# A change to a kernel

A Trainium2 kernel in Tile. Each change is traced through the code before it is run; then its result is given, and at the end why.

## The inputs

From the reference program:

~~~python
D_MODEL = 1024
BATCH = 1
SEQ = 1024
DEPTH = 2
N_A_LAYERS = DEPTH // 2
N_B_LAYERS = DEPTH - N_A_LAYERS
RET_HEADS = 4
RET_QK_DIM = 256
RET_V_DIM = 512
RET_WIDTH = RET_HEADS * RET_V_DIM
RET_QK_WIDTH = RET_HEADS * RET_QK_DIM
RET_CHUNK = 128
ROPE_BASE = 10000.0
SB_HEADS = 8
SB_QK_DIM = 128
SB_V_DIM = 256
SB_QK_WIDTH = SB_HEADS * SB_QK_DIM
SB_WIDTH = SB_HEADS * SB_V_DIM
SB_BLOCK = 128
EPS = 1e-6
kernel_name = "yoco_retention_stickbreaking_hybrid"
_drawn_inputs = setup_inputs
def setup_inputs(seed: int = 0) -> dict:
    key = jax.random.key(seed)
    ks = jax.random.split(key, 12)
    d = D_MODEL
    ret_in_cols = 2 * RET_QK_WIDTH + 2 * RET_WIDTH
    sb_in_cols = SB_QK_WIDTH + SB_WIDTH
    kv_cols = SB_QK_WIDTH + SB_WIDTH
    def gain(k, shape):
        return 1.0 + 0.02 * jax.random.normal(k, shape, jnp.float32)
    def dense(k, shape, fan_in):
        return jax.random.normal(k, shape, jnp.float32) * (fan_in ** -0.5)
    return {
        "x": jax.random.normal(ks[0], (BATCH, SEQ, d), jnp.float32),
        "ret_norm_pre": gain(ks[1], (N_A_LAYERS, d)),
        "ret_w_in": dense(ks[2], (N_A_LAYERS, d, ret_in_cols), d),
        "ret_w_out": dense(ks[3], (N_A_LAYERS, RET_WIDTH, d), RET_WIDTH),
        "ret_norm_post": gain(ks[4], (N_A_LAYERS, d)),
        "kv_norm": gain(ks[5], (d,)),
        "w_kv": dense(ks[6], (d, kv_cols), d),
        "sb_norm_pre": gain(ks[7], (N_B_LAYERS, d)),
        "sb_w_in": dense(ks[8], (N_B_LAYERS, d, sb_in_cols), d),
        "sb_w_out": dense(ks[9], (N_B_LAYERS, SB_WIDTH, d), SB_WIDTH),
        "sb_norm_post": gain(ks[10], (N_B_LAYERS, d)),
    }
def setup_inputs(seed=0):
    import zlib
    import numpy as np
    out = dict(_drawn_inputs(seed))
    spreads = {}
    factors = {'ret_norm_post': 3.309, 'kv_norm': 4.223, 'sb_norm_pre': 4.375, 'sb_norm_post': 5.052}
    for name, (base, spread) in spreads.items():
        noise = np.random.default_rng([zlib.crc32(name.encode()), seed]).standard_normal(out[name].shape)
        drawn = base * np.exp(spread * noise) if base else spread * noise
        out[name] = __import__('jax').numpy.asarray(drawn.astype(out[name].dtype))
    for name, factor in factors.items():
        out[name] = (out[name] * factor).astype(out[name].dtype)
    return out
~~~

## The kernel

This version passes the check below. Parts that the changes do not touch are left out, as marked.

~~~python
import math
from contextlib import ExitStack
import numpy as np
import concourse.bass as bass
import concourse.tile as tile
from concourse import mybir
from concourse._compat import with_exitstack
F32 = mybir.dt.float32
F32R = mybir.dt.float32r
AF = mybir.ActivationFunctionType
ALU = mybir.AluOpType
D = 1024
SEQ = 1024
HT = 512
NH = 4
QK = 256
VD = 512
NPAIR = 4
# ... lines 19 to 21 left out
LEAD = 2
QSCALE = 1.0 / math.sqrt(128.0)
G_PRE, G_POST, G_KV, G_SB, G_SBPOST = range(5)
# ... lines 25 to 37 left out
    def __init__(self, pool, shape, dt, name, tag=None, bufs=None, psum=False, dram=False):
        self.pool, self.shape, self.dt, self.name, self.tag, self.bufs = pool, list(shape), dt, name, tag, bufs
        self.psum, self.dram = psum, dram
        self.real, self.log, self.users, self.left = None, [], 0, 0
        self.at = None
        n = math.prod(self.shape[1:])
        self.grain = 64 if n > 64 else 1
        self.view = View(self, (), np.arange(n, dtype=np.int32).reshape([1] + self.shape[1:]))
    def ap(self):
        if self.real is None:
            kw = dict(tag=self.tag, bufs=self.bufs) if self.bufs else {}
            self.real = self.pool.tile(self.shape, self.dt, name=self.name, **kw)
        return self.real
class View:
    def __init__(self, tile, chain, cells):
        self.tile, self.chain, self.cells = tile, chain, cells
# ... lines 54 to 89 left out
    def ap(self):
        x = self.tile.ap()
        for name, a, kw in self.chain:
            x = x[a[0]] if name == "__getitem__" else getattr(x, name)(*a, **kw)
        return x
# ... lines 95 to 112 left out
    def __init__(self, nc):
        self.nc, self.ops, self.last_weights, self.placed = nc, [], None, set()
        for e, name in enumerate(ENGINES):
            setattr(self, name, Engine(self, e, name))
    def tile(self, pool, shape, dt, name, tag=None, **kw):
        t = Tile(pool, shape, dt, name, tag=tag, **kw)
        if tag is None or tag not in self.placed:
            self.placed.add(tag)
            t.ap()
        return t.view
    def add(self, engine, method, args, kw):
        o = Op()
        o.i, o.engine, o.method, o.args, o.kw = len(self.ops), engine, method, args, kw
# ... lines 126 to 150 left out
        small = sum(1 for x in ins[1:] if x.size() <= 4 < n)
# ... lines 152 to 197 left out
    def __init__(self, rec, e, name):
        self._rec, self._e, self._name = rec, e, name
    def __getattr__(self, method):
        return lambda *a, **kw: self._rec.add(self._e, method, a, kw)
def in_turn_of_buffers(ops):
# ... lines 203 to 206 left out
    live, placed, put, waiting = {}, [None] * len(ops), [], []
# ... lines 208 to 237 left out
class Plan:
# ... lines 239 to 255 left out
        for seq in self.turn.values():
# ... lines 257 to 263 left out
        late = [0.0] * len(self.ops)
# ... lines 265 to 273 left out
    def run(self, late, look=True):
# ... lines 275 to 286 left out
        ahead = {tag: list(seq) for tag, seq in self.turn.items()}
        left = {t: len(u) for t, u in self.users.items()}
        last = dict.fromkeys(self.users, 0.0)
# ... lines 290 to 293 left out
        order = []
# ... lines 295 to 387 left out
    def best(self, rounds=3):
# ... lines 389 to 395 left out
        for _ in range(rounds):
            late = self.limits(when, t + 9000.0)
            order, start, end = self.run(late)
# ... lines 399 to 406 left out
def trunk(ctx, tc, xT, wts, gains, trig, ident_in, cols, grow_in, out):
    nc = rec = Recorder(tc.nc)
    sb = ctx.enter_context(tc.tile_pool(name="sb", bufs=1))
    ps = ctx.enter_context(tc.tile_pool(name="ps", bufs=1, space=bass.MemoryType.PSUM))
    dr = ctx.enter_context(tc.tile_pool(name="dr", bufs=1, space=bass.MemoryType.DRAM))
    BUFS = dict(b=28, f=25, w=7, small=24, col=8, ma=2, mb=2, z=2, o=2)
    GROUP = dict(xh="b", v="b", A="b", AT="b", S="b", ko="b", sgn="b", sc0="b", sc1="b", sc2="f", sc3="f", raw="b", wraw="f", f2="f",
                 sg="f", vo="f", tab="f", acc="f", qk="w", oT="w", whl="w", op="w", on="w")
    cnt = [0]
    def S(tag, shape, dt=F32):
        cnt[0] += 1
        group = GROUP.get(tag, tag)
        return rec.tile(sb, [128] + list(shape), dt, f"{tag}{cnt[0]}", tag=group, bufs=BUFS[group])
    def PS(tag):
        cnt[0] += 1
        return rec.tile(ps, [128, 512], F32, f"p{tag}{cnt[0]}", tag=tag, bufs=BUFS[tag], psum=True)
    def DRAM(name, dt):
        return rec.tile(dr, [128, 1024], dt, name, dram=True)
# ... lines 425 to 428 left out
    def dma(dst, src, eng=nc.sync):
        eng.dma_start(dst.bitcast(F32), src.bitcast(F32))
    V, A_, G, MM = nc.vector, nc.scalar, nc.gpsimd, nc.tensor.matmul
# ... lines 432 to 441 left out
    onesr = rec.tile(sb, [128, 128], F32R, "onesr")
    ones = rec.tile(sb, [128, 128], F32, "ones")
    V.memset(ones[:], 1.0)
    V.tensor_copy(onesr[:], ones[:])
    rouse = PS("z")
    for _ in range(8):
        MM(rouse[:].rearrange("p (a b) -> p a b", a=4), onesr[:], onesr[:].unsqueeze(1).broadcast_to([128, 4, 128]), start=True, stop=True)
    banks4 = ("ma", "ma", "mb", "mb")
    def late_constants():
        dma(ident[:], ident_in)
        dma(cc[:], cols)
        V.tensor_scalar(ncc[:], cc[:, 0:16], -1.0, None, ALU.mult)
# ... lines 454 to 468 stand in the diff
        MM(p, lh, rl, start=False, stop=False, **kw)
        MM(p, ll, rh, start=False, stop=stop, **kw)
    class Chunks(list):
        def __init__(self, chunks, pre=None):
            super().__init__(chunks)
            self.pre = pre
        def __getitem__(self, i):
            x = super().__getitem__(i)
            return Chunks(x, None if i.start else self.pre) if isinstance(i, slice) else x
        def __add__(self, other):
            turn = self[-2]
            def both():
                other.pre()
                turn()
            return Chunks(list(self)[:-2] + [both, self[-1]] + list(other), self.pre)
    def ahead(n, make):
        box = {}
        def get(u):
            if u < n and u not in box:
# ... lines 488 to 603 stand in the diff
            if nxt and nxt.pre and i == len(main) - 2:
                nxt.pre()
            m()
            for k, (steps, lead, tail) in enumerate(sides):
                n = len(main) - lead - tail
                upto = min(len(steps), len(steps) * max(0, i + 1 - lead) // n)
                while done[k] < upto:
                    steps[done[k]]()
                    done[k] += 1
    def sumsq(acc, src, c, eng):
        if not acc:
            acc.append(S("acc", [512]))
            A_.activation(acc[0][:], src, AF.Square)
        else:
            t = S("f2", [512])
            A_.activation(t[:], src, AF.Square)
            eng.tensor_tensor(acc[0][:], acc[0][:], t[:], ALU.add)
    def rstd_col(acc):
        p = PS("z")
        for b in range(4):
            MM(p[:, b:b + 1], acc[:, 128 * b:128 * b + 128], ones[:, 0:1], start=True, stop=True)
        ms = S("small", [4])
        V.tensor_scalar(ms[:], p[:, 0:4], 1.0 / D, EPS, ALU.mult, ALU.add)
        col = S("col", [4])
        G.tensor_tensor(col[:], ms[:], mhalf[:, 0:4], ALU.pow)
        return col
    def diag(col):
        d = hl("sgn")
        for b in range(4):
            n = slice(128 * b, 128 * b + 128)
            V.tensor_scalar(d[:, 0, n], ident[:], col[:, b:b + 1], None, ALU.mult)
            V.scalar_tensor_tensor(d[:, 1, n], ident[:], col[:, b:b + 1], f32(d[:, 0, n]), ALU.mult, ALU.subtract)
        return d
# ... lines 637 to 649 left out
    def keep_row(d):
        p = PS("z")
        for l in range(2):
            MM(p[:], onesr[:], d[:, l, :], start=l == 0, stop=l == 1)
        row = S("acc", [512])
        A_.activation(row[:], p[:], AF.Copy)
        return row
    def split(dst, src, scale=None):
        if scale is None:
            A_.activation(dst[0], src, AF.Copy)
            V.tensor_tensor(dst[1], src, f32(dst[0]), ALU.subtract)
        else:
            A_.activation(dst[0], src, AF.Copy, scale=scale)
            V.scalar_tensor_tensor(dst[1], src, scale, f32(dst[0]), ALU.mult, ALU.subtract)
# ... lines 664 to 670 stand in the diff
    aqk_d = [[[rec.tile(dr, [128, 512], F32, f"aqk{t}{h}{n}", dram=True) for n in range(4)] for h in range(NH)] for t in range(2)]
# ... lines 672 to 677 stand in the diff
    def a_prep():
        X = Ctx()
        X.op = {n: [None] * 4 for n in range(1, 8)}
        X.u = {7: [None] * 4, 2: [None] * 4}
        X.raw = [[None] * 4, [None] * 4]
        X.acc, X.col, X.d, X.row = [None, None], [None, None], [None, None], [None, None]
        X.cos, X.sin, X.big = [None, None], [None, None], {}
        def tables():
            for t in range(2):
                X.cos[t], X.sin[t] = S("tab", [512]), S("tab", [512])
                dma(X.cos[t][:], trig[0, :, HT * t:HT * t + HT])
                dma(X.sin[t][:], trig[1, :, HT * t:HT * t + HT])
        def hi_lo(x, src, scale=None):
# ... lines 691 to 695 left out
        def load(t, i, parts=(1, 0)):
            if X.raw[t][i] is None:
                X.raw[t][i] = S("S", [2, 512])
            raw = X.raw[t][i]
            for c in parts:
                k = 128 * (i + 4 * c)
                for o, w in ((0, 128), (128, 384)) if t and i == 0 and c else ((0, 512),):
                    dma(raw[:, c, o:o + w], xT[k:k + 128, HT * t + o:HT * t + o + w])
# ... lines 704 to 729 left out
        def col(t):
# ... lines 731 to 733 left out
        def row(t):
            X.row[t] = keep_row(X.d[t])
# ... lines 736 to 768 left out
        X.load, X.unnormed, X.squares, X.tables = load, unnormed, squares, tables
        X.stat = [[lambda f=f, t=t: f(t) for f in (col, dia, row)] for t in range(2)]
        X.late = [lambda f=f, i=i: f(i) for f in (op56, op34, op27) for i in range(4)]
        X.op1 = [lambda i=i: op1(i) for i in range(4)]
        return X
    def rope(x1, x2, cos, sin):
        t1, t2, t3, t4 = [S("f2", [512]) for _ in range(4)]
# ... lines 776 to 782 left out
    class AHead:
        def __init__(self, t, h):
            self.t, self.h = t, h
# ... lines 786 to 803 left out
        def scores(self):
# ... lines 805 to 816 left out
            def score(jb):
# ... lines 818 to 824 left out
                G.affine_select(s[:, :, 0:128], f32(s[:, :, 0:128]), [[0, 2], [1, 128]], ALU.is_ge, 0.0,
                                base=0, channel_multiplier=-1)
# ... lines 827 to 830 left out
        def mix(self):
# ... lines 832 to 857 left out
            def o(ib):
# ... lines 859 to 863 left out
                blocks = range(ib + 1) if self.t or ib < 3 else (3,)
# ... lines 865 to 883 left out
            late = []
# ... lines 885 to 891 left out
            def first():
# ... lines 893 to 901 left out
        def gate(self):
            box = {}
            def step(ib):
# ... lines 905 to 907 left out
                V.tensor_tensor(on, on, self.sg[ib][:], ALU.mult)
                pt = PS("z")
                il = slice(128 * ib, 128 * ib + 128)
                for e in range(4):
                    nc.tensor.transpose(pt[:, 128 * e:128 * e + 128], on[:, 128 * e:128 * e + 128], ident[:])
                A_.activation(o[:, :, il], pt[:].rearrange("p (e n) -> p e n", e=4), AF.Copy)
                if ib == 3:
# ... lines 915 to 923 stand in the diff
        def pieces(self, x):
            return x[:, 0, :], x[:, 1, :]
        def weights(self, n, i):
            def load(j, half):
                raw = S("raw", [1024])
                dma(raw[:], wts[self.base + 8 * j + 4 * half + i])
                return raw
            def plus(a, b):
                V.tensor_tensor(a[:], a[:], b[:], ALU.add)
                return a
            w = S("whl", [2, 1024], F32R)
            if n in (1, 2, 4):
                a = load(*{1: (0, 0), 2: (0, 1), 4: (1, 1)}[n])
            elif n == 7:
                a = plus(load(1, 0), load(0, 0))
            elif n == 6:
                a = self.s[i]
            elif n == 5:
                a = self.s[i] = plus(load(1, 0), load(1, 1))
            else:
                a = plus(self.s[i], load(0, 0))
                a = plus(load(0, 1), a)
            split(self.pieces(w), a[:])
            return w
# ... lines 948 to 954 stand in the diff
                a = load(*{1: (1, 0), 2: (1, 1), 3: (0, 1)}[n])
            elif n in (5, 7):
                a, b = (load(1, 0), load(0, 0)) if n == 5 else (load(0, 1), load(0, 0))
                V.tensor_tensor(a[:], a[:], b[:], ALU.subtract)
                if n == 5:
                    self.x[i] = a
            else:
                a, b = self.x[i], load(0, 1) if n == 6 else load(1, 1)
# ... lines 963 to 970 stand in the diff
                k[n, b] = S("f2", [512])
                A_.activation(k[n, b][:], p[:], AF.Copy)
            elif n == 6:
                u, y = S("f2", [512]), self.y(0, 0, b)
                V.tensor_tensor(u[:], p[:], k[1, b][:], ALU.add)
                V.tensor_tensor(y, u[:], k[3, b][:], ALU.add)
                k[6, b] = u
                self.put(0, 0, b, y)
            elif n == 7:
                u, y = k[6, b], self.y(0, 1, b)
                V.tensor_tensor(u[:], p[:], u[:], ALU.add)
                V.scalar_tensor_tensor(y, u[:], -1.0, k[5, b][:], ALU.mult, ALU.subtract)
                self.put(0, 1, b, y)
            elif n == 4:
                y = self.y(1, 1, b)
                V.scalar_tensor_tensor(y, p[:], -1.0, k[6, b][:], ALU.mult, ALU.subtract)
                self.put(1, 1, b, y)
            else:
# ... lines 989 to 998 stand in the diff
                self.get(at)
                self.get(at + 1)
                if i == 0 and n != 3:
                    self.banks[n] = [PS(tag) for tag in banks4]
            w, x = self.get(at)
            banks = self.banks[5 if n == 3 else n]
# ... lines 1005 to 1011 stand in the diff
        def chunks(self, *which):
            first = self.units.index((which[0], 0))
            return Chunks([lambda n=n, i=i, kk=kk: self.chunk(n, i, kk) for n in which for i in range(4) for kk in range(2)],
                          lambda: self.get(first))
    def a_post(t, acc, hold):
        box = {}
        def stat1():
            box["col"] = rstd_col(acc[0])
        def stat2():
            box["d"] = short_row(box["col"]) if t else diag(box["col"])
        def row():
            box["rows"] = psum_row(box["d"]) if t else keep_row(box["d"])
            box["acc"] = S("acc", [512])
        def load(k):
            y, raw = box[k] = hold[k % 4][:, k // 4], S("tab", [512])
            dma(raw[:], xT[128 * k:128 * k + 128, HT * t:HT * t + HT])
        def add(k):
            c2, c = divmod(k, 2)
            y, raw = box[k]
            V.scalar_tensor_tensor(y[:], y[:], gcol(G_POST, k), box["rows"][:], ALU.mult, ALU.mult)
            V.tensor_tensor(y[:], y[:], raw[:], ALU.add)
            dma(h_d[t][c2][:, 512 * c:512 * c + 512], y[:])
# ... lines 1034 to 1039 left out
                V.tensor_tensor(box["acc"][:], box["acc"][:], raw[:], ALU.add)
# ... lines 1041 to 1043 left out
    def in_turn(n, lead, load, add, square=None):
# ... lines 1045 to 1056 left out
    def pair(k):
        if k % 3 == 2:
            return S("tab", [512]), S("tab", [512])
        x = S("S", [2, 512])
        return x[:, 0], x[:, 1]
    def c_stats(t):
        box = {}
        def dia():
            box["d"] = short_row(colh[t]) if t else diag(colh[t])
        def row():
            rowh[t] = psum_row(box["d"]) if t else keep_row(box["d"])
        return [dia, row]
    def h_rows(t, i, hold):
        raw = hold[t][i]
        V.tensor_tensor(raw[:], raw[:], rowh[t][:].unsqueeze(1).broadcast_to([128, 2, 512]), ALU.mult)
        return raw
    def c_prep(hold):
        X = Ctx()
        X.op = {n: [None] * 4 for n in range(1, 8)}
        X.raw = [None] * 4
        X.big = {}
# ... lines 1078 to 1086 left out
        def early(i, c):
# ... lines 1088 to 1090 left out
        def rows(i):
            a, b = X.raw[i], h_rows(1, i, hold)
            t6 = S("f2", [512])
            V.tensor_tensor(a[:, 0], a[:, 0], b[:, 0], ALU.subtract)
            V.scalar_tensor_tensor(t6[:], a[:, 0], -1.0, b[:, 1], ALU.mult, ALU.subtract)
            V.scalar_tensor_tensor(a[:, 1], t6[:], -1.0, a[:, 1], ALU.mult, ALU.subtract)
            hi_lo(6, i, t6[:])
            X.raw[i] = a, b
# ... lines 1099 to 1108 left out
        return X, [lambda i=i: early(i, 1) for i in range(4)], [lambda i=i: early(i, 0) for i in range(4)], \
            [lambda f=f, i=i: f(i) for f in (rows, fives, sevens, rest) for i in range(4)]
    class Group:
        def __init__(self, base, kind, gain, X, banks, order, early=(), keep=True, alone=False):
# ... lines 1113 to 1127 left out
        def left(self, n, i):
# ... lines 1129 to 1134 left out
            def load(j, half, kt):
                raw = S("wraw", [512])
                dma(raw[:], wts[self.base + 4 * j + 2 * half + kt // 2, :, 512 * (kt % 2):512 * (kt % 2) + 512])
                return raw[:]
# ... lines 1139 to 1180 left out
        def put(self, t, j, b, src, sign):
            kind = self.kind
            if self.turned:
                t = 1 - t
            scale = None if sign > 0 else -1.0
# ... lines 1186 to 1192 left out
            elif kind in "KQ":
                h = 4 * j + b
                if kind == "Q":
                    scale = QSCALE * sign
# ... lines 1197 to 1211 left out
        def chunks(self, *which):
            kept, early = self.kept, self.early
# ... lines 1214 to 1220 left out
            def scaled(n, b, x, res=None):
                c = kept[n, b]
                res = res or c
                if self.raw:
                    col = self.X.col[0 if n == 7 else 1][:, b:b + 1]
# ... lines 1226 to 1233 left out
            def done(n, b, p):
# ... lines 1235 to 1267 left out
            def chunk(n, i, kk):
                at = self.units.index((n, i))
# ... lines 1270 to 1280 left out
                banks = self.banks[self.onto.get(n, n)]
                fresh = n in self.starts
                x = (self.X.u if self.raw and n in early else self.X.op)[n][kt]
                if self.base == 0 and n == 2 and kt < 2:
                    cl = slice(512 * kk, 512 * kk + 512)
# ... lines 1286 to 1289 left out
                for b in range(4):
                    p = banks[b]
                    if self.kind[0] in "Vvg":
                        bl, cl = slice(128 * b, 128 * b + 128), slice(512 * kk, 512 * kk + 512)
                        mm3(p[:], x[:, 0, bl], x[:, 1, bl], w[:, 0, cl], w[:, 1, cl], fresh and kt == 0, kt == 3, goes_on=not fresh)
                    else:
                        cl = slice(512 * kk + 128 * b, 512 * kk + 128 * b + 128)
                        mm3(p[:], w[:, 0, cl], w[:, 1, cl], x[:, 0, :], x[:, 1, :], fresh and kt == 0, kt == 3, goes_on=not fresh)
                if kt == 3:
                    for b in range(4):
                        done(n, b, banks[b])
            first, last = self.units.index((which[0], 0)), self.units.index((which[-1], 1))
            return Chunks([lambda n=n, i=i, kk=kk: chunk(n, i, kk) for n in which for i in range(2) for kk in range(2)],
# ... lines 1303 to 1316 stand in the diff
                dma(flat(x), kq_d[self.t][self.pr][n][:])
            if self.t:
                self.ko = hl("ko")
                dma(flat(self.ko), kq_d[0][self.pr][hh][:])
            if hh == 0:
                self.v = []
                for b in range(4):
                    x = S("v", [2, 2, 256], F32R)
                    dma(x[:].rearrange("p h l e -> p (h l e)"), v_d[self.t][self.pr][b][:])
                    self.v.append(x)
        def rows(self, hh):
            box = {}
            def row(tb, part):
# ... lines 1330 to 1332 left out
                K, Q, off = self.kq[hh], self.kq[2 + hh], self.off
# ... lines 1334 to 1353 left out
        def mix(self, hh):
            blocks = ([(0, s) for s in range(4)] if self.t else []) + [(1, s) for s in range(4)]
            nb = len(blocks)
            at, vv = [None] * nb, [None] * nb
            box = {}
            def turn(i):
# ... lines 1360 to 1372 left out
                tl = slice(128 * t0, 512)
                split((at[i][:, 0, tl], at[i][:, 1, tl]), p[:, tl])
            def mul(i):
                own, s = blocks[i]
                tl = slice(128 * s if own else 0, 512)
                if i == 0:
                    box["po"] = [PS("o"), PS("o")]
                    box["g"] = []
                    for e in range(2):
                        g = S("sg", [512])
                        dma(g[:], g_d[self.t][self.pr][2 * hh + e][:])
                        box["g"].append(g)
                vh, vl = vv[i]
                for e in range(2):
                    el = slice(128 * e, 128 * e + 128)
                    mm3(box["po"][e][:, tl], vh[:, el], vl[:, el], at[i][:, 0, tl], at[i][:, 1, tl], i == 0, i == nb - 1)
            def step(i):
                if i < nb:
                    turn(i)
# ... lines 1392 to 1430 stand in the diff
            if tb == 0:
# ... lines 1432 to 1481 stand in the diff
        def go(main, sides=None):
            if pend:
                m, s = pend.pop()
                merge(m, *(s() if s else []), nxt=main)
# ... lines 1486 to 1499 stand in the diff
            def sides():
                x = [(U[k].mix() + U[k].give + U[k].gate(), 0, 0)]
                if k < 7:
                    x.append((U[k + 1].scores(), 0, 0))
                return x
            return sides
        main = groups[0].chunks(2)
        X.load(1, 0, (1,))
        X.unnormed(1, 0)
        main.pre()
# ... lines 1510 to 1522 left out
        go(groups[4].chunks(7), lambda: [(X.late[:4], 0, 0)])
        for at, group in enumerate(groups):
            if at == 0:
                go(group.chunks(*order[0]), lambda: [(X.late[4:], 0, 4)])
            elif at == 5:
                go(group.chunks(1, 2))
                go(group.chunks(6), lambda: [(U[0].scores(), 0, 0)])
                for k, n in enumerate((7, 4, 5, 3)):
                    go(group.chunks(n), unit(k))
            else:
                if at == 2:
# ... lines 1534 to 1540 stand in the diff
        X, load, plain, late = c_prep(hold)
        post0, post1 = a_post(0, acc[0], hold[0]), []
        go(Y.chunks(4), lambda: [(post0[:9], 0, 0)])
# ... lines 1544 to 1592 stand in the diff
        rec.emit(order)
def _shape_constants():
    half = QK // 2
    inv = (np.float32(1.0) / (np.float32(10000.0) ** (np.arange(half, dtype=np.float32) / np.float32(half)))).astype(np.float32)
    ang = (np.arange(SEQ, dtype=np.float32)[None, :] * inv[:, None]).astype(np.float32)
    trig = np.stack([np.cos(ang.astype(np.float64)), np.sin(ang.astype(np.float64))]).astype(np.float32)
    cols = np.zeros((128, 32), np.float64)
    p = np.arange(128, dtype=np.float64)
    for h in range(NH):
        for b in range(4):
            lg = math.log1p(-(2.0 ** (-5.0 - h)))
            t = 128 * b + p
            cols[:, 4 * h + b] = np.exp(-lg * t)
            cols[:, 16 + 4 * h + b] = EPS * 256.0 * np.exp(-2.0 * lg * t)
# ... lines 1607 to 1616 stand in the diff
    from concourse.bass_utils import run_bass_kernel_spmd
    x = np.asarray(x)
    wi, wo = np.asarray(ret_w_in)[0], np.asarray(ret_w_out)[0]
    wk, si, so = np.asarray(w_kv), np.asarray(sb_w_in)[0], np.asarray(sb_w_out)[0]
# ... lines 1621 to 1635 stand in the diff
    ins = {
        "xT": np.ascontiguousarray(x[0].T),
        "wts": np.ascontiguousarray(np.concatenate(units)),
        "gains": np.ascontiguousarray(gains.transpose(2, 0, 1).reshape(128, 40)),
        "trig": trig,
        "ident": ident,
        "cols": cols,
        "grow": np.ascontiguousarray(np.broadcast_to(np.asarray(sb_norm_post).reshape(1, D), (128, D))),
    }
    nc = bacc.Bacc("TRN2", target_bir_lowering=False, num_devices=1, dynamic_dma_scratch_size=1024)
    arrays, args = {}, []
# ... lines 1647 to 1655 stand in the diff
~~~

## The check

Each version is built for the chip and then run in the instruction-level simulator with its race detector on. The run must end, and the outputs must be finite and agree with the reference within bounds. A version can fail by a data race, a semaphore race, a deadlock, NaN or inf, wrong values, a read of memory that it has not written, or a refusal by the build. The simulator fills memory that was never written with NaN and refuses most reads of bytes that still belong to an earlier tile. Tile gives a tile its slot at its first write; tiles of one tag take their slots in the order in which the code first writes them, while other ready work may be reordered; a deadlock over slots is found when the kernel is built.

## Change 1, to the kernel above

~~~diff
--- before.py
+++ after.py
@@ -454,15 +454,6 @@
         V.tensor_copy(identr[:], ident[:])
     def gcol(which, c):
         return gn[:, which * 8 + c:which * 8 + c + 1]
-    def unit(idx, gain=None):
-        w = S("whl", [2, 1024], F32R)
-        for c in range(2):
-            o = 512 * c
-            raw = S("wraw", [512])
-            dma(raw[:], wts[idx, :, o:o + 512])
-            for a, b, g in [(p[0] - o, p[1] - o, p[2]) for p in gain if o <= p[0] < o + 512] if gain else [(0, 512, None)]:
-                split((w[:, 0, o + a:o + b], w[:, 1, o + a:o + b]), raw[:, a:b], g)
-        return w
     def mm3(p, lh, ll, rh, rl, start, stop, goes_on=False):
         kw = dict(skip_group_check=True) if goes_on else {}
         MM(p, lh, rh, start=start, stop=False, **kw)
@@ -488,116 +479,6 @@
                 box[u] = make(u)
             return box.get(u)
         return get
-    def proj(base, xh, typ, evac, gain=None):
-        box = {}
-        get = ahead(4, lambda kk: unit(base + kk, gain(kk) if gain else None))
-        def chunk(j):
-            kk, half, c = j // 4, j // 2 % 2, j % 2
-            i = 2 * kk + c
-            if j == 0:
-                box["b"] = [PS(n) for n in banks4]
-            w, x, banks = get(kk), xh[i], box["b"]
-            if j % 4 == LEAD:
-                get(kk + 1)
-            for b in (2 * half, 2 * half + 1):
-                bl = slice(128 * b, 128 * b + 128)
-                if typ == "N":
-                    n = slice(512 * c + 128 * b, 512 * c + 128 * b + 128)
-                    mm3(banks[b][:], w[:, 0, n], w[:, 1, n], x[:, 0, :], x[:, 1, :], i == 0, i == 7)
-                else:
-                    n = slice(512 * c, 512 * c + 512)
-                    mm3(banks[b][:], x[:, 0, bl], x[:, 1, bl], w[:, 0, n], w[:, 1, n], i == 0, i == 7)
-            if j >= 12 and c:
-                evac(2 * half, banks)
-        return Chunks([lambda j=j: chunk(j) for j in range(16)], lambda: get(0))
-    def outproj(base, oT, y_d, first, acc=None, tags=None, hold=None):
-        box = {}
-        get = ahead(4, lambda ng: unit(base + ng))
-        def sum_so_far(c):
-            if hold is None:
-                y = S("f2", [512])
-            else:
-                if c < 4:
-                    hold.append(S("S", [2, 512]))
-                y = hold[c % 4][:, c // 4]
-            if not first:
-                dma(y[:], y_d[c])
-            return y
-        sums = ahead(8, sum_so_far)
-        def chunk(j):
-            c, half = divmod(j, 2)
-            ng, b = divmod(c, 2)
-            w = get(ng)
-            if j % 4 == LEAD:
-                get(ng + 1)
-            if half == 0:
-                box["p"] = PS(tags[c % 4] if tags and c < 4 else banks4[c % 4])
-                sums(c)
-                if not first:
-                    sums(c + 1)
-                    sums(c + 2)
-            p, y = box["p"], sums(c)
-            for e in (2 * half, 2 * half + 1):
-                n = slice(256 * e + 128 * b, 256 * e + 128 * b + 128)
-                mm3(p[:], w[:, 0, n], w[:, 1, n], oT()[e][:, 0, :], oT()[e][:, 1, :], e == 0, e == 3)
-            if half == 0:
-                return
-            if first:
-                A_.activation(y[:], p[:], AF.Copy)
-            else:
-                V.tensor_tensor(y[:], p[:], y[:], ALU.add)
-            if hold is None:
-                dma(y_d[c], y[:])
-            if acc is not None:
-                sumsq(acc, y[:], c, G if hold is None else V)
-        def pre():
-            get(0)
-            if not first:
-                sums(0)
-                sums(1)
-        return Chunks([lambda j=j: chunk(j) for j in range(16)], pre)
-    def outproj_rows(base, oT, y_d, first, done=None):
-        box = {}
-        get = ahead(4, lambda u: unit(base + u))
-        def sum_so_far(c):
-            y = S("f2", [512])
-            if not first:
-                dma(y[:], y_d[c])
-            return y
-        sums = ahead(8, sum_so_far)
-        def chunk(j):
-            c, half = divmod(j, 2)
-            nh, tb = divmod(c, 4)
-            w = get(2 * nh + half)
-            if tb == 2:
-                get(2 * nh + half + 1)
-            if half == 0:
-                box["p"] = PS(banks4[c % 4])
-                sums(c)
-                if not first:
-                    sums(c + 1)
-                    sums(c + 2)
-            p, y, tl = box["p"], sums(c), slice(128 * tb, 128 * tb + 128)
-            for e in range(2):
-                x, n = oT()[2 * half + e], slice(512 * e, 512 * e + 512)
-                k = 2 * half + e
-                mm3(p[:], x[:, 0, tl], x[:, 1, tl], w[:, 0, n], w[:, 1, n], k == 0, k == 3)
-            if half == 0:
-                return
-            if first:
-                A_.activation(y[:], p[:], AF.Copy)
-            else:
-                V.tensor_tensor(y[:], p[:], y[:], ALU.add)
-            if done:
-                done(nh, tb, y)
-            else:
-                dma(y_d[c], y[:])
-        def pre():
-            get(0)
-            if not first:
-                sums(0)
-                sums(1)
-        return Chunks([lambda j=j: chunk(j) for j in range(16)], pre)
     def merge(main, *sides, nxt=None):
         done = [0] * len(sides)
         for i, m in enumerate(main):
@@ -664,7 +545,6 @@
     def flat(x):
         return x[:, :, :].rearrange("p a b -> p (a b)")
     st_d = [[DRAM(f"st{h}{d}", F32R) for d in range(2)] for h in range(NH)]
-    y_d = [[rec.tile(dr, [128, 512], F32, f"y{t}{c}", dram=True) for c in range(8)] for t in range(2)]
     h_d = [[DRAM(f"h{t}{c}", F32) for c in range(4)] for t in range(2)]
     o_d = [[[DRAM(f"o{t}{h}{n}", F32) for n in range(2)] for h in range(NH)] for t in range(2)]
     av_d = [[[rec.tile(dr, [128, 512], F32, f"av{t}{h}{b}", dram=True) for b in range(4)] for h in range(NH)] for t in range(2)]
@@ -672,6 +552,7 @@
     ag_d = [[[rec.tile(dr, [128, 512], F32, f"ag{t}{h}{b}", dram=True) for b in range(4)] for h in range(NH)] for t in range(2)]
     kq_d = [[[DRAM(f"kq{t}{p}{n}", F32R) for n in range(4)] for p in range(NPAIR)] for t in range(2)]
     v_d = [[[DRAM(f"v{t}{p}{b}", F32R) for b in range(4)] for p in range(NPAIR)] for t in range(2)]
+    oc_d = [[[DRAM(f"oc{t}{p}{n}", F32) for n in range(2)] for p in range(NPAIR)] for t in range(2)]
     g_d = [[[rec.tile(dr, [128, 512], F32, f"g{t}{p}{f}", dram=True) for f in range(4)] for p in range(NPAIR)] for t in range(2)]
     class Ctx:
         pass
@@ -915,9 +796,9 @@
                     for n in range(2):
                         dma(o_d[self.t][self.h][n][:], o[:, 2 * n:2 * n + 2].rearrange("p a b -> p (a b)"))
             return [lambda ib=ib: step(ib) for ib in range(4)]
-    class AOut:
-        def __init__(self, base, hold, acc):
-            self.base, self.hold, self.acc = base, hold, acc
+    class Out:
+        def __init__(self, base, o_d, turned, y, put):
+            self.base, self.o_d, self.turned, self.y, self.put = base, o_d, turned, y, put
             self.units = [(n, i) for n in (1, 5, 3, 6, 7, 4, 2) for i in range(4)]
             self.get = ahead(28, lambda at: (self.weights(*self.units[at]), self.operand(*self.units[at])))
             self.banks, self.kept, self.s, self.x = {}, {}, {}, {}
@@ -948,7 +829,7 @@
         def operand(self, n, i):
             def load(t, half):
                 raw = S("raw", [1024])
-                dma(raw[:], o_d[t][2 * half + i // 2][i % 2][:])
+                dma(raw[:], self.o_d[t][2 * half + i // 2][i % 2][:])
                 return raw
             x = S("op", [2, 1024], F32R)
             if n in (1, 2, 3):
@@ -963,8 +844,6 @@
                 V.scalar_tensor_tensor(a[:], a[:], -1.0, b[:], ALU.mult, ALU.subtract)
             split(self.pieces(x), a[:])
             return x
-        def put(self, t, j, b, y):
-            sumsq(self.acc[t], y, 4 * j + b, V)
         def done(self, n, b, p):
             k = self.kept
             if n in (1, 5, 3):
@@ -989,10 +868,6 @@
                 y = self.y(1, 0, b)
                 V.tensor_tensor(y, p[:], k[1, b][:], ALU.add)
                 self.put(1, 0, b, y)
-        def y(self, t, j, b):
-            if self.hold[t][b] is None:
-                self.hold[t][b] = S("S", [2, 512])
-            return self.hold[t][b][:, j]
         def chunk(self, n, i, kk):
             at = self.units.index((n, i))
             if kk == 0:
@@ -1005,7 +880,8 @@
             sl = slice(512 * kk, 512 * kk + 512)
             for b in range(4):
                 cl = slice(512 * kk + 128 * b, 512 * kk + 128 * b + 128)
-                mm3(banks[b][:], w[:, 0, cl], w[:, 1, cl], x[:, 0, sl], x[:, 1, sl], n != 3 and i + kk == 0, i == 3 and kk == 1, goes_on=n == 3)
+                l, r = (x, w) if self.turned else (w, x)
+                mm3(banks[b][:], l[:, 0, cl], l[:, 1, cl], r[:, 0, sl], r[:, 1, sl], n != 3 and i + kk == 0, i == 3 and kk == 1, goes_on=n == 3)
             if i == 3 and kk == 1:
                 for b in range(4):
                     self.done(n, b, banks[b])
@@ -1303,14 +1179,9 @@
                           lambda: self.get(first))
     class CPair:
         def __init__(self, t, pr):
-            self.t, self.pr, self.base, self.off = t, pr, 112 + 16 * t + 4 * pr, HT * t
-            self.oT = [None] * 4
+            self.t, self.pr, self.off = t, pr, HT * t
             self.A = [[], []]
             self.kq = [None] * 4
-        def out(self, y_d, acc=None, done=None):
-            if self.t:
-                return outproj_rows(self.base, lambda: self.oT, y_d, self.pr == 0, done)
-            return outproj(self.base, lambda: self.oT, y_d, self.pr == 0, acc)
         def load(self, hh):
             for n in (hh, 2 + hh):
                 x = self.kq[n] = hl("ko")
@@ -1392,39 +1263,17 @@
                 if i >= SKEW:
                     mul(i - SKEW)
             def gate():
+                o = S("S", [2, 512])
                 for e in range(2):
-                    j = 2 * hh + e
-                    g = box["g"][e]
-                    V.tensor_tensor(g[:], box["po"][e][:], g[:], ALU.mult)
-                    if e == 0:
-                        self.o = S("oT", [2, 2, 512], F32R)
-                    x = self.oT[j] = self.o[:, e]
-                    split((x[:, 0, :], x[:, 1, :]), g[:])
+                    V.tensor_tensor(o[:, e], box["po"][e][:], box["g"][e][:], ALU.mult)
+                dma(oc_d[self.t][self.pr][hh][:], o[:].rearrange("p a b -> p (a b)"))
             return [lambda i=i: step(i) for i in range(nb + SKEW)] + [gate]
-    def c_post(t, y_d, acc):
-        box = {}
-        def stat1():
-            box["col"] = rstd_col(acc[0])
-        def stat2():
-            box["d"] = diag(box["col"])
-        def row():
-            box["rows"] = keep_row(box["d"])
-        def load(k):
-            c2, c = divmod(k, 2)
-            y, raw = box[k] = pair(k)
-            dma(y[:], y_d[k])
-            dma(raw[:], h_d[t][c2][:, 512 * c:512 * c + 512])
-        def add(k):
-            y, raw = box[k]
-            V.scalar_tensor_tensor(y[:], y[:], gcol(G_SBPOST, k), box["rows"][:], ALU.mult, ALU.mult)
-            V.tensor_tensor(y[:], y[:], raw[:], ALU.add)
-            dma(out[128 * k:128 * k + 128, HT * t:HT * t + HT], y[:])
-        return [stat1, stat2, row] + in_turn(8, 2, load, add)
-    def finish():
+    def finish(t):
         ht, box, parts = [], {}, [None] * 4
         def fetch():
-            box["g"] = S("A", [1024])
-            dma(box["g"][:], grow_in)
+            if not gain:
+                gain.append(S("A", [1024]))
+                dma(gain[0][:], grow_in)
             for _ in range(4):
                 ht.append(S("A", [1024]))
         def turn(nh, tb):
@@ -1432,50 +1281,36 @@
                 box["h"] = []
                 for c2 in (2 * nh, 2 * nh + 1):
                     h = S("A", [1024])
-                    dma(h[:], h_d[1][c2][:])
+                    dma(h[:], h_d[t][c2][:])
                     box["h"].append(h)
             p = PS("z")
             for k in range(4):
                 o = 512 * (k % 2) + 128 * tb
                 nc.tensor.transpose(p[:, 128 * k:128 * k + 128], box["h"][k // 2][:, o:o + 128], ident[:])
             A_.activation(ht[tb][:, 512 * nh:512 * nh + 512], p[:], AF.Copy)
-        def write(y, r, h, rows):
-            V.scalar_tensor_tensor(y[:], y[:], r[:], h, ALU.mult, ALU.add)
-            dma(rows, y[:])
-        scaled = {}
         def done(nh, tb, y):
-            ms, q = S("small", [1]), S("f2", [512])
-            A_.activation(q[:], y[:], AF.Square, scale=1.0 / math.sqrt(D), accum_out=ms[:])
-            if nh:
-                m0, y0 = parts[tb]
-                r = S("col", [4])
-                A_.activation(ms[:], ms[:], AF.Sqrt, bias=m0[:])
-                V.reciprocal(r[:, 0:1], ms[:])
-            else:
+            ms, q, cl = S("small", [1]), S("f2", [512]), slice(512 * nh, 512 * nh + 512)
+            A_.activation(q[:], y, AF.Square, scale=1.0 / math.sqrt(D), accum_out=ms[:])
+            if parts[tb] is None:
                 if tb == 0:
                     A_.activation(warm[:, 0:1], ms[:], AF.Sqrt)
                 V.tensor_scalar(ms[:], ms[:], EPS, None, ALU.add)
-            both = None
-            if tb < 2:
-                if nh == 0:
-                    scaled[tb] = S("A", [1024])
-                both = scaled[tb]
-                z = both[:, 512 * nh:512 * nh + 512]
-            else:
-                z = S("f2", [512])
-            V.tensor_tensor(z[:], y[:], box["g"][:, 512 * nh:512 * nh + 512], ALU.mult)
-            if nh == 0:
+                z = S("A", [1024])
+                V.tensor_tensor(z[:, cl], y, gain[0][:, cl], ALU.mult)
                 parts[tb] = ms, z
                 return
-            y = z
-            rows = out.rearrange("(t h) c -> t h c", h=2)[128 * tb:128 * tb + 128, :, HT:]
-            if both is None:
-                write(y0, r[:, 0:1], ht[tb][:, 0:512], rows[:, 0])
-                write(y, r[:, 0:1], ht[tb][:, 512:1024], rows[:, 1])
-            else:
-                V.scalar_tensor_tensor(both[:], both[:], r[:, 0:1], ht[tb][:], ALU.mult, ALU.add)
-                dma(rows, both[:].rearrange("p (h c) -> p h c", h=2))
+            m0, z = parts[tb]
+            r = S("col", [4])
+            A_.activation(ms[:], ms[:], AF.Sqrt, bias=m0[:])
+            V.reciprocal(r[:, 0:1], ms[:])
+            V.tensor_tensor(z[:, cl], y, gain[0][:, cl], ALU.mult)
+            rows = out[HT * t + 128 * tb:HT * t + 128 * tb + 128, :]
+            for c in (1 - nh, nh) if t and tb >= 2 else (None,):
+                n = slice(512 * c, 512 * c + 512) if c is not None else slice(0, 1024)
+                V.scalar_tensor_tensor(z[:, n], z[:, n], r[:, 0:1], ht[tb][:, n], ALU.mult, ALU.add)
+                dma(rows[:, n], z[:, n])
         return [fetch] + [lambda nh=nh, tb=tb: turn(nh, tb) for nh in range(2) for tb in range(4)], done
+    gain = []
     colh, rowh = [None, None], [None, None]
     def run():
         pend = []
@@ -1486,14 +1321,14 @@
             if main is not None:
                 pend.append((main, sides))
         sets = (banks4, ("z", "z", "o", "o"))
-        def make_groups(base, kinds, X, early, keep, last=(2, 1, 6, 5, 3, 7, 4)):
-            order = [tuple(n for n in ((1, 2, 6, 5, 7, 3, 4) if at < 5 else last) if n not in early[at]) for at in range(6)]
-            return order, [Group(base + 8 * at, kind, gain, X, sets[::-1] if at % 2 and at < 5 else sets, order[at], early[at], keep[at], at == 5 and last[0] == 1)
+        def make_groups(base, kinds, X, early, keep, alone):
+            order = [tuple(n for n in ((1, 2, 6, 7, 4, 5, 3) if at in alone else (1, 2, 6, 5, 7, 3, 4)) if n not in early[at]) for at in range(6)]
+            return order, [Group(base + 8 * at, kind, gain, X, sets[::-1] if at % 2 and at not in alone else sets, order[at], early[at], keep[at], at in alone)
                            for at, (kind, gain) in enumerate(kinds)]
         X = a_prep()
         kinds = (("v0", None), ("g0", None), ("k", None), ("q", None), ("v1", None), ("g1", None))
         early = ((2, 7), (2, 7), (), (), (2, 7), ())
-        order, groups = make_groups(0, kinds, X, early, (True, False, True, True, False, True), (1, 2, 6, 7, 4, 5, 3))
+        order, groups = make_groups(0, kinds, X, early, (True, False, True, True, False, True), (5,))
         order[4] = (1, 6, 4, 5, 3)
         U = [AHead(t, h) for t, h in ((0, 0), (1, 0), (0, 1), (1, 1), (0, 2), (0, 3), (1, 2), (1, 3))]
         def unit(k):
@@ -1534,7 +1369,11 @@
                     X.tables()
                 go(group.chunks(*order[at]))
         hold, acc = [[None] * 4 for _ in range(2)], [[], []]
-        Y = AOut(48, hold, acc)
+        def held(t, j, b):
+            if hold[t][b] is None:
+                hold[t][b] = S("S", [2, 512])
+            return hold[t][b][:, j]
+        Y = Out(48, o_d, False, held, lambda t, j, b, y: sumsq(acc[t], y, 4 * j + b, V))
         for k, n in enumerate((1, 5, 3, 6)):
             go(Y.chunks(n), unit(4 + k))
         go(Y.chunks(7))
@@ -1544,49 +1383,38 @@
         go(Y.chunks(2), lambda: [(post0[9:] + c_stats(0) + load, 0, 0)])
         kinds = (("K", G_KV), ("Q", G_SB), ("V0", G_KV), ("G0", G_SB), ("V1", G_KV), ("G1", G_SB))
         early = ((2,), (2,), (2,), (2,), (2,), (2,))
-        order, groups = make_groups(64, kinds, X, early, (False,) * 6)
+        order, groups = make_groups(64, kinds, X, early, (False,) * 6, (4, 5))
         post = a_post(1, acc[1], hold[1])
         steps = [[(post[:3], 2, 0)], [(plain + post[3:6], 0, 0)], [(post[6:9], 0, 0)], [(post[9:], 0, 0)], [(c_stats(1), 0, 0)], [(late[:2], 0, 0)]]
         for at in range(6):
             go(groups[at].chunks(2), lambda at=at: steps[at])
-        P = [[CPair(t, p) for p in range(NPAIR)] for t in range(2)]
-        for at, group in enumerate(groups):
-            if at < 5:
-                go(group.chunks(*order[at]), (lambda: [(late[2:], 0, 16)]) if at == 0 else None)
-            else:
-                go(group.chunks(*order[at][:-2]))
-                go(group.chunks(7), lambda: [(P[0][0].rows(0) + P[0][0].mix(0), 0, 0)])
-                go(group.chunks(4), lambda: [(P[0][0].rows(1) + P[0][0].mix(1), 0, 0), (P[0][1].rows(0), 0, 0)])
+        heads = [(0, 0), (0, 1), (1, 0), (1, 1), (0, 2), (0, 3), (1, 2), (1, 3)]
+        P = {h: CPair(*h) for h in heads}
+        seq = [(h, hh) for h in heads for hh in range(2)]
+        def head(k):
+            h, hh = seq[k]
+            x = [(P[h].mix(hh), 0, 0)]
+            if k + 1 < len(seq):
+                h, hh = seq[k + 1]
+                x.append((P[h].rows(hh), 0, 0))
+            return x
+        for at, group in enumerate(groups[:4]):
+            go(group.chunks(*order[at]), (lambda: [(late[2:], 0, 16)]) if at == 0 else None)
+        for at, first in ((4, 0), (5, 4)):
+            n = order[at]
+            go(groups[at].chunks(n[0]), None if first else lambda: [(P[seq[0][0]].rows(0), 0, 0)])
+            for k in range(4):
+                go(groups[at].chunks(n[k + 1]), lambda k=k: head(first + k))
+            go(groups[at].chunks(n[5]))
+        turns, done = zip(*[finish(t) for t in range(2)])
+        Y = Out(112, oc_d, True, lambda t, j, b: S("f2", [512])[:], lambda t, j, b, y: done[t](j, b, y))
+        for k, n in enumerate((1, 5, 3, 6)):
+            for half in range(2):
+                go(Y.chunks(n)[4 * half:4 * half + 4], lambda k=k, half=half: head(8 + 2 * k + half))
+        go(Y.chunks(7), lambda: [(turns[0], 0, 0)])
+        go(Y.chunks(4), lambda: [(turns[1], 0, 0)])
+        go(Y.chunks(2))
         go(None)
-        heads = [(0, 0), (0, 1), (1, 0), (0, 2), (1, 1), (0, 3), (1, 2), (1, 3)]
-        fill = [None, (0, 0), (0, 1), (1, 0), (0, 2), (1, 1), (0, 3), (1, 2)]
-        seq = [(t, p, hh) for t, p in heads for hh in range(2)]
-        acc, post = [], []
-        turns, done = finish()
-        for k, (t, p, hh) in enumerate(seq):
-            if k < 2:
-                continue
-            steps = P[t][p].mix(hh)
-            rows = []
-            if k + 1 < len(seq):
-                t1, p1, hh1 = seq[k + 1]
-                rows = P[t1][p1].rows(hh1)
-            f = fill[k // 2]
-            if f is None:
-                merge(steps, (rows, 0, 0))
-                continue
-            if hh == 0:
-                out_c = P[f[0]][f[1]].out(y_d[f[0]], acc if f == (0, 3) else None)
-                out_c.pre()
-            side = []
-            if k >= 14:
-                side = post[:6] if k == 14 else post[6:]
-            merge(out_c[:8] if hh == 0 else out_c[8:], (steps, 0, 0), (rows, 0, 0), (side, 0, 0), (turns if k == 15 else [], 0, 0))
-            if f == (0, 3) and hh == 1:
-                post = c_post(0, y_d[0], acc)
-        last = P[1][3].out(y_d[1], done=done)
-        last.pre()
-        merge(last)
     run()
     end, order, start = Plan(in_turn_of_buffers(rec.ops)).best()
     with tc.manual_schedule():
@@ -1607,10 +1435,6 @@
     return trig, np.eye(128, dtype=np.float32), cols.astype(np.float32)
 def _in_units(w):
     return w.reshape(4, 2, 128, 512).transpose(0, 2, 1, 3).reshape(4, 128, 1024)
-def _out_units(w):
-    return w.reshape(4, 128, 4, 256).transpose(2, 1, 0, 3).reshape(4, 128, 1024)
-def _row_units(w):
-    return w.reshape(2, 2, 128, 2, 512).transpose(3, 0, 2, 1, 4).reshape(4, 128, 1024)
 def kernel(x, ret_norm_pre, ret_w_in, ret_w_out, ret_norm_post, kv_norm, w_kv,
            sb_norm_pre, sb_w_in, sb_w_out, sb_norm_post):
     import concourse.bacc as bacc
@@ -1621,15 +1445,11 @@
     units = []
     for a in (2048, 4096, 1024, 0, 3072, 5120):
         units += [_in_units(wi[:, a:a + 512]), _in_units(wi[:, a + 512:a + 1024])]
-    for j in range(2):
-        for half in range(2):
-            units.append(_in_units(wo[1024 * half:1024 * half + 1024, 512 * j:512 * j + 512]))
+    blocks = [(slice(1024 * half, 1024 * half + 1024), slice(512 * j, 512 * j + 512)) for j in range(2) for half in range(2)]
+    units += [_in_units(wo[b]) for b in blocks]
     for w, a in ((wk, 0), (si, 0), (wk, 1024), (si, 1024), (wk, 2048), (si, 2048)):
         units += [_in_units(w[:, a:a + 512]), _in_units(w[:, a + 512:a + 1024])]
-    for p in range(NPAIR):
-        units.append(_out_units(so[512 * p:512 * p + 512]))
-    for p in range(NPAIR):
-        units.append(_row_units(so[512 * p:512 * p + 512]))
+    units += [_in_units(so[b]) for b in blocks]
     gains = np.stack([np.asarray(g).reshape(8, 128) for g in
                       (ret_norm_pre, ret_norm_post, kv_norm, sb_norm_pre, sb_norm_post)])
     trig, ident, cols = _shape_constants()
@@ -1647,9 +1467,8 @@
     for name, a in ins.items():
         arrays[f"in_{name}_dram"] = a
         args.append(nc.dram_tensor(f"in_{name}_dram", a.shape, mybir.dt.from_np(a.dtype), kind="ExternalInput").ap())
-    args.append(nc.dram_tensor("out_0_dram", (D, SEQ), F32, kind="ExternalOutput").ap())
+    args.append(nc.dram_tensor("out_0_dram", (SEQ, D), F32, kind="ExternalOutput").ap())
     with tile.TileContext(nc) as tc:
         trunk(tc, *args)
     r = run_bass_kernel_spmd(nc, [arrays], core_ids=[0])
-    o = r.results[0]["out_0_dram"]
-    return np.concatenate([o[:, :HT].T, o[:, HT:].reshape(HT, D)])[None]
+    return r.results[0]["out_0_dram"][None]
~~~

### Trace

1. The diff, in its order:
- Hunk 1 removes `unit`, which used tags `whl` and `wraw`.
- Hunk 2 removes `proj`, `outproj` and `outproj_rows`, which used PSUM tags from `banks4`.
- Hunk 3 removes DRAM `y_d`. Hunk 4 adds `oc_d`, [128,1024] F32 per (t, pair, n).
- Hunks 5 to 10 turn `AOut` into `Out(base, o_d, turned, y, put)`: `operand` reads `self.o_d`, the methods `put` and `y` become arguments, and matmul operands swap when turned.
- Hunk 11 drops `base`, `oT` and `out` from `CPair`.
- Hunk 12 makes `gate` write an `S` tile and DMA it to `oc_d`. It also removes `c_post` and changes `finish()` to `finish(t)`, whose `fetch` fills a shared list `gain`.
- Hunk 13 reworks `turn` and `done`, with z in tag `A` (group `b`, 28 slots), and adds `gain = []`.
- Hunks 14 and 15 give `make_groups` an `alone` tuple.
- Hunk 16 builds `Y` for half A with callbacks.
- Hunk 17 is the new schedule of heads, with output product 112.
- The host hunks drop the old unit packers, append `so` by blocks, and make the output (SEQ, D).

2. Weight indices. Six groups of 8 units give 0..47, the first `Out` has 48..63, the next groups 64..111, and the second `Out` 112..127. `blocks` runs j outer and half inner, four units each, so unit `base + 8*j + 4*half + i` is right. The last is 112 + 8 + 4 + 3 = 127 of 128 units. This closes in bounds.

3. Contraction rows. Does `oc_d` line up with `so`? Unit i of a half holds rows 1024*half + 256*i + 128*kk. `operand` loads `self.o_d[t][2 * half + i // 2][i % 2]`, so the pair is 2*half + i//2 and hh is i%2. `gate` places e at columns 512*e, and a head pair covers rows 512*pr + 256*hh + 128*e. For half=1, i=3, kk=1 the unit gives 1024+768+128 = 1920; the operand has pr=3, hh=1, e=1 and gives 1536+256+128 = 1920. They agree.

4. Turned product. `l, r = (x, w)`: stationary x[:, 0, cl] is 128 tokens, moving w[:, 0, sl] is 512 features, and the output is [128 tokens, 512 features] in one bank of 512 fp32. The pieces are F32R, as before. `put` then receives (t, j, b) as token half, feature half and token block, which matches `done[t](j, b, y)`. Legal.

5. `gate` operands. `V.tensor_tensor(o[:, e], box["po"][e][:], box["g"][e][:], ALU.mult)` has one PSUM input and one SBUF input and writes F32 to SBUF. The Trainium skill's PSUM page allows at most one tensor input from PSUM on VectorE, so this is legal. Both halves of `o` are written for e=0 and 1 before the DMA.

6. Who writes `oc_d` before product 1 reads it? Product 1 of `Y` is traced with `head(8)` onwards. Its operand has t=0, half 0, so pairs 0 and 1 of t=0, which are seq 0..3 and are traced in `head(0)` to `head(3)` during group 4. Product 5 in the x operand loads (1,0) and (0,0), that is pairs 0 and 1 of both t, seq 0..7. Product 3 loads (0,1), that is pairs 2 and 3 of t=0, seq 8..11. `head(8)` to `head(11)` run beside products 1 and 5. Product 3's first operand may be prefetched by `nxt.pre()` at the next-to-last chunk of product 5's second half. That is (3, 0), pair 2 hh 0, seq 8, whose gate was traced beside product 1. It closes. Product 6 takes `load(0, 1)`: the n=6 path reads t=0 pairs 2 and 3, already produced. Product 7's pair of loads is t=0 only. Product 2, `load(1, 1)`, comes after `head(15)`.

7. Orders of groups 4 and 5. The base `(1, 2, 6, 7, 4, 5, 3)` without early 2 leaves (1, 6, 7, 4, 5, 3), six entries. `n[0]` is product 1, `n[k + 1]` for k 0..3 gives 6, 7, 4, 5, and `n[5]` is 3. The index is in range. How `alone` maps banks together with an early 2 is in lines left out of `Group`, so that stays open.

8. Reads of `v_d` and `g_d` by pair. Seq 0..7 are pairs 0 and 1, whose V0 and G0 are groups 2 and 3, finished earlier. `head(7)` also traces the rows of seq[8], pair 2, whose `load` reads `v_d[0][2]` from V1, group 4; that is complete before group 5. It closes.

9. The shared list `gain`. `gain = []` runs in `trunk` before `run()`. The only printed writer is `fetch`: `if not gain: gain.append(S("A", [1024]))`. The reader is `done`, in both branches and first in its first: `V.tensor_tensor(z[:, cl], y, gain[0][:, cl], ALU.mult)`. Is `fetch` always traced before the first `done`?

10. Where `done` is first called. `Out.done` for n == 6 does `self.put(0, 0, b, y)` at once, and `put` is `lambda t, j, b, y: done[t](j, b, y)`. Products 1, 5 and 3 only copy to `kept`. So the first call is `done[0](0, 0, y)`, from the chunk with n=6, i=3, kk=1.

11. Deferral. `go` holds the given main part in `pend` and merges it on the next `go`. Could that place product 6 after `fetch`?
- Trip k=3, half=1 calls `go(Y.chunks(6)[4:8], head(15))`, which is held.
- `go(Y.chunks(7), lambda: [(turns[0], 0, 0)])` pops that entry and runs `merge(m, *s(), nxt=main)` on it, with m = chunks (2,0), (2,1), (3,0), (3,1) of product 6 and sides = `head(15)`, that is the mix of seq[15] alone.
- At i=2 `nxt.pre()` only calls `self.get(first)` for product 7, a load and split of weights and operand.
- At i=3 `m()` runs chunk (3,1) and so `self.done(6, 0, banks[0])`.
- Only the following `go(Y.chunks(4), ...)` merges product 7 with `turns[0]`, whose first entry is `fetch`.

So `fetch` is traced after all four product-6 calls.

12. The effect. At the first `done`, `parts[0] is None` is true, `tb == 0` records the warming Sqrt, `z = S("A", [1024])` is made, and then `gain[0]` is evaluated in Python on an empty list. This is an index error while instructions are being recorded, before `Plan` and emission. Could another binding of `gain` rescue it? The comprehension variable `gain` in `make_groups` and the parameter of `Group.__init__` are local to their scopes, and `gain = []` is the last printed binding that `finish` closes over. Creating the two `finish(t)` results only builds the lists of lambdas; it runs no `fetch`.

13. Remaining places. In the second branch of `done` for t=1, the order is nh=1 (product 4) then nh=0 (product 2). `parts[tb] is None` handles that, and `(1 - nh, nh)` writes both halves. `ht` is filled by `turns[1]` beside product 4, ahead of its use in product 2; for t=0, `ht` is used in product 7's `done`. With 8 main chunks and 9 turns, the last `m()` runs before the turns left over. At i=7 only `9 * 7 // 8` = 7 turns have run. `ht[tb]` exists, but turns (1,2) and (1,3) are traced after `done(7)`. That would be a second fault of order, reading unwritten halves of `ht[2]` and `ht[3]`, but it is met later.

14. Weighing. The empty `gain` is certain on every schedule, since it arises in the Python tracing itself. It precedes planning, slot assignment and simulation, so the late `ht` writes are never reached. The forecast is that no kernel is produced and the build stops with an error.

Verdict before the run: the build refuses it (chance of passing: 4 in 100).

### Result

The version was refused by the build.

~~~text
IndexError: list index out of range
  line 887, in chunk: self.done(n, b, banks[b])
  line 857, in done: self.put(0, 0, b, y)
  line 1410, in <lambda>: Y = Out(112, oc_d, True, lambda t, j, b: S("f2", [512])[:], lambda t, j, b, y: done[t](j, b, y))
  line 1299, in done: V.tensor_tensor(z[:, cl], y, gain[0][:, cl], ALU.mult)
~~~

## Trying a fix

Steps 10 to 12 found it: product 6 (line 887) reaches line 857, the lambda at 1410 and `gain[0]` at 1299 on an empty list. The load must be traced at first use. Step 13's late `turns[0]` needs a tail of one chunk as well.

~~~diff
--- before.py
+++ after.py
@@ -1271,8 +1271,10 @@
     def finish(t):
         ht, box, parts = [], {}, [None] * 4
-        def fetch():
+        def grow():
             if not gain:
                 gain.append(S("A", [1024]))
                 dma(gain[0][:], grow_in)
+            return gain[0]
+        def fetch():
             for _ in range(4):
                 ht.append(S("A", [1024]))
@@ -1296,6 +1298,6 @@
                     A_.activation(warm[:, 0:1], ms[:], AF.Sqrt)
                 V.tensor_scalar(ms[:], ms[:], EPS, None, ALU.add)
-                z = S("A", [1024])
-                V.tensor_tensor(z[:, cl], y, gain[0][:, cl], ALU.mult)
+                g, z = grow(), S("A", [1024])
+                V.tensor_tensor(z[:, cl], y, g[:, cl], ALU.mult)
                 parts[tb] = ms, z
                 return
@@ -1412,5 +1414,5 @@
             for half in range(2):
                 go(Y.chunks(n)[4 * half:4 * half + 4], lambda k=k, half=half: head(8 + 2 * k + half))
-        go(Y.chunks(7), lambda: [(turns[0], 0, 0)])
+        go(Y.chunks(7), lambda: [(turns[0], 0, 1)])
         go(Y.chunks(4), lambda: [(turns[1], 0, 0)])
         go(Y.chunks(2))
~~~

The first `done` now traces the gain's DMA before its read, and later calls reuse the tile. With tail 1, all 9 turns are traced by i=6 of product 7, so `ht` is whole before the reads at i=7. The gain takes one of the 28 slots of group `b` from product 6 on, which should fit beside z, `ht` and held operands. The left-out bank mapping for `alone` with early product 2, and the slot plan, remain the main risks. Chance of passing: 72 in 100.

The patched version passed the check.

The run confirms that change 1 with both parts of the patch, `grow` and the tail of 1, passes the check; the patched version was not run on a chip. `grow` cures the fault, since the DMA is recorded before the first read. First use is only the latest place for it: by the code, a call of `grow` recorded earlier would also keep the list from being empty, though this was not run. The tail of 1 was not tested alone, so its need rests on the count in step 13. With the tail the nine turns are recorded beside seven chunks of product 7, and none after its last.

## Why change 1 failed

The rule comes from Python and the recorder: a chunk's callbacks run when the chunk is merged, so a list that they index must be filled by then. Before the change, `turns` was a side of the merge at `k == 15`, and `merge(last)`, the first to call `done`, came after it; thus `fetch` and every turn preceded each `done`. The change moved `done` ahead of `turns[0]`.

On a chip. The build refuses this version, so no program exists and nothing reaches a chip.

The trace in hindsight. The forecast was right, and steps 9 to 12 decided it. Step 6 is false in "Product 1 ... operand has t=0, half 0": `operand` has `1: (1, 0)`, so t=1, half 0, seq 4..7, recorded beside group 5; its conclusion still holds. Step 1 misnumbers: "Hunks 5 to 10 turn `AOut`" is 5 to 9, "Hunk 11 drops `base`" is 10, `gate` ("Hunk 12") is 11, `turn` and `done` ("Hunk 13") are 12, `make_groups` ("Hunks 14 and 15") is 13, `Y` for half A ("Hunk 16") is 14, the schedule ("Hunk 17") is 15. Step 13's second fault is real by the code: two turns follow the last chunk. The patched version lacks it, since 9 * 7 // 7 = 9. Step 7 left a doubt on unprinted `Group` lines, and the patched version passed with them untouched; step 8 assumes that `rows` calls `load`, also unprinted.

To carry over. When a tile is created or written in a side step and read by a callback of the main chunks, trace the deferred `go`/`merge` order to the first callback, and count how many side steps have run before the last main chunk.
